# A change to a kernel

A Trainium2 kernel in raw Bass. Each change is traced through the code before it is run; then its result is given, and at the end why.

## The inputs

From the reference program:

~~~python
D_MODEL = 1024
BATCH = 1
SEQ = 512
DEPTH = 1
ATT_PATTERNS = ((128, 1), (512, 4), (2048, 16))
ATT_GROUPS = len(ATT_PATTERNS)
ATT_HEADS = 8
ATT_HEAD_DIM = 64
ATT_WIDTH = ATT_HEADS * ATT_HEAD_DIM
ATT_BLOCK = 128
RWKV_WIDTH = D_MODEL
RWKV_HEAD_DIM = 64
RWKV_HEADS = RWKV_WIDTH // RWKV_HEAD_DIM
DECAY_LORA = 64
AAA_LORA = 64
GATE_LORA = 160
D_FF = 2816
CONV_WIDTH = 3
N_BRANCHES = 2
ATT_IN = ATT_GROUPS * 3 * ATT_WIDTH
RWKV_IN = 3 * RWKV_WIDTH + DECAY_LORA + AAA_LORA + GATE_LORA
GATE_IN = N_BRANCHES * D_MODEL
N_IN = ATT_IN + RWKV_IN + GATE_IN
RMS_EPS = 1e-6
GN_EPS = 64e-5
CHUNK = 64
Q_BLOCK = 128
MLA_HEADS = 8
MLA_NOPE = 64
MLA_ROPE = 32
MLA_QK = MLA_NOPE + MLA_ROPE
MLA_V = 64
Q_LORA = 256
KV_LORA = 128
ROPE_BASE = 10000.0
CA_HEADS = 8
CA_HEAD_DIM = 64
LEFT_CHUNKS = 8
BAND = (LEFT_CHUNKS + 1) * CHUNK
MAX_REL = 256
MLA_WIDTH = MLA_HEADS * MLA_V
CA_WIDTH = CA_HEADS * CA_HEAD_DIM
N_GROUPS = 4
EXPERTS_PER_GROUP = 8
TOP_K = 2
EXPERT_FF = 256
def setup_inputs(seed=0):
    out = dict(first_inputs(seed))
    for name, value in second_inputs(seed + 1).items():
        if name != "x":
            out[name + "_2"] = value
    return out
def setup_inputs(seed=0):
    import zlib
    import numpy as np
    out = dict(_drawn_inputs(seed))
    spreads = {}
    factors = {'norm1_w': 2.967,
     'b_gate': 4.536,
     'w2': 7.34,
     'a0': 4.233,
     'k_k': 4.53,
     'k_a': 3.9,
     'lnx_w': 4.505,
     'lnx_b': 7.19,
     'conv_b': 3.769,
     'g_mix_2': 4.79,
     'g_q_2': 8.0,
     'g_kv_2': 8.0,
     'b_rg_2': 18.691,
     'b_re_2': 17.972,
     'g_final_2': 7.793,
     'g_ffn_2': 5.404}
    for name, (base, spread) in spreads.items():
        noise = np.random.default_rng([zlib.crc32(name.encode()), seed]).standard_normal(out[name].shape)
        drawn = base * np.exp(spread * noise) if base else spread * noise
        out[name] = __import__('jax').numpy.asarray(drawn.astype(out[name].dtype))
    for name, factor in factors.items():
        out[name] = (out[name] * factor).astype(out[name].dtype)
    return out
~~~

## The kernel

This version passes the check below. Parts that the changes do not touch are left out, as marked.

~~~python
from contextlib import ExitStack
import numpy as np
import concourse.bass as bass
from concourse import mybir
F32 = mybir.dt.float32
F32R = mybir.dt.float32r
I32 = mybir.dt.int32
ACT = mybir.ActivationFunctionType
ALU = mybir.AluOpType
AX = mybir.AxisListType
P = 128
T = 512
D = 1024
KT = D // P
# ... lines 15 to 22 left out
NEG = -1e30
# ... lines 24 to 34 left out
def shape_constants():
    p = np.arange(P)[:, None]
    parts = []
    at = {}
    def add(name, a):
        at[name] = (sum(x.shape[1] for x in parts), a.shape[1])
        parts.append(np.ascontiguousarray(a, dtype=np.float32))
# ... lines 42 to 94 left out
    if engine in PRODUCTS[i][1]:
# ... lines 96 to 101 left out
        self.eng, self.sem, self.n, self.off = eng, sem, 0, 0
# ... lines 103 to 106 left out
    def done(self, ins):
        self.eng.wait_ge(self.sem, self(ins))
def build(nc, a, stop=99):
    with ExitStack() as ctx:
        offset_of = {}
        def sb(name, shape, dt=F32):
            offset_of[name] = -(-nc.sbuf_base // 32) * 32
            return ctx.enter_context(nc.sbuf_tensor(name, shape, dt))
        def sem(name):
            return ctx.enter_context(nc.semaphore(name))
# ... lines 117 to 120 left out
        small = sb("small", [P, 160])
        hT = sb("hT", [P, KT, T])[:, :, :]
        arena = sb("arena", [P, 37888])
        ps = ctx.enter_context(nc.psum_tensor("ps", [P, 8, 512], F32))
        def area(at, *dims):
            n = int(np.prod(dims))
            v = arena[:, at:at + n]
            if len(dims) == 1:
                return v
            if len(dims) == 2:
                return v.rearrange("p (a b) -> p a b", b=dims[1])
            return v.rearrange("p (a b c) -> p a b c", b=dims[1], c=dims[2])
# ... lines 133 to 137 left out
        ident, ones, headones, eye64 = cst("ident"), cst("ones"), cst("headones"), cst("eye64")
        ACC = area(36608, 5, 256)
# ... lines 140 to 153 left out
        QK = area(0, 24, T)
        VT = area(12288, 4, 1536)
        masks = area(18432, 1792)
        near, every4, every16 = masks[:, 0:256], masks[:, 256:768], masks[:, 768:1280]
# ... lines 158 to 162 left out
        H_HIGH = rounded("h_high", offset_of["arena"] + 19456 * 4, KT, T)
        H1_HIGH = rounded("h1_high", offset_of["arena"] + 24320 * 4, KT, T)
        W1_HIGH = rounded("w1_high", offset_of["arena"] + 20224 * 4, 2, SLOT)
        H_LOW = rounded("h_low", offset_of["hT"], KT, T)
# ... lines 167 to 173 left out
        QA, KA = area(6656, 8, T), area(10752, 8, T)
        VA = area(14848, 4, T)
        QB, KB, VB = area(16896, 4, T), area(18944, 4, T), area(20992, 4, T)
# ... lines 177 to 184 stand in the diff
        ANG = area(31232, 4, T)
        BROW = area(33280, 640)
        merged2, gate2 = area(6656, KT, T), area(4096, 2, T)
# ... lines 188 to 195 left out
        C2S = small[:, 88:96]
        mod2 = small[:, 96:144]
# ... lines 198 to 200 left out
        SEL, F1, F2 = [area(15136 + 128 * i_, 4, 32) for i_ in range(3)]
        RK, RM = area(15520, 4, 32), area(15648, 4, 34)
        NRD, SINK = area(15844, 4), area(15848, 12)
        IDX = area(15796, 8).bitcast(mybir.dt.uint32)
        WGT, ROW0, RANK2, RANK_IN, WGT_IN = [area(15804 + 8 * i_, 8) for i_ in range(5)]
# ... lines 206 to 213 stand in the diff
        RSTD = sb("rstd", [P, T])[:, :]
        full = [sem(f"full{i}") for i in range(R)]
        half_done = sem("half_done")
        freed = {"A": sem("freed_by_act"), "D": sem("freed_by_dve")}
        act_link, dve_link, pool_link = sem("act_link"), sem("dve_link"), sem("pool_link")
# ... lines 219 to 229 left out
        stepped, state_ready = sem("stepped"), sem("state_ready")
        y_made, mean_made, var_made, g_made = sem("y_made"), sem("mean_made"), sem("var_made"), sem("g_made")
# ... lines 232 to 240 stand in the diff
        silu_c, got_bias, got_pos, got_router = sem("silu_c"), sem("got_bias"), sem("got_positions"), sem("got_router")
        bias_row, bias_out = sem("bias_row"), sem("bias_out")
# ... lines 243 to 265 left out
        def full_value(m):
            up0, up1 = FIRST["up"], FIRST["up"] + 22
            ups = sum(1 for x in range(up0, min(m, up1 - 1) + 1) if x % R == m % R)
# ... lines 269 to 273 left out
        def bc(v, n):
            return v.unsqueeze(2).broadcast_to([v.shape[0], v.shape[1], n])
        def rep(v, n):
# ... lines 277 to 316 stand in the diff
            for src, dst in ((a["consts"][:, 0:CONST_AT["near"][0]], const[:]), (a["cols"], cols[:])):
                sp.dma_start(dst, src).then_inc(got_const, 16)
            xv = a["x"].rearrange("(k p) t -> p k t", p=P)
            n = [0]
            def load(src, parts=P):
                m = n[0]
                n[0] += 1
                if m >= R:
                    sp.wait_ge(half_done, 2 * (m - R) + 2)
                size = src.shape[1] * src.shape[2]
                dst = ring[0:parts, m % R, 0:size].rearrange("p (k c) -> p k c", c=src.shape[2])
                sp.dma_start(dst, src).then_inc(full[m % R], 16)
            def wcols(w, c0, nc_=256):
                return w.rearrange("(k p) c -> p k c", p=P)[:, :, c0:c0 + nc_]
            for j in range(8):
                load(wcols(a["w_ada"], j * 256))
                if j == 1:
                    sp.dma_start(x_in, xv).then_inc(got_x, 16)
            sp.dma_start(W2A2[0:64, :], a["w2"]).then_inc(got_lora, 16)
            sp.dma_start(W2A2[64:128, :], a["a2"]).then_inc(got_lora, 16)
            def load_ada(step):
                for i in ADA_STEPS[step]:
                    if i >= 2:
                        sp.wait_ge(ada_used, i - 1)
                    name, j = ("w_ada", 8 + i // 2) if i < 32 else ("w_ada_2", (i - 32) // 2)
                    rows = a[name].rearrange("(k p) c -> p k c", p=P)[:, i % 2 * 4:i % 2 * 4 + 4]
                    sp.dma_start(ADA_TILE[i % 2], rows[:, :, j * 256:j * 256 + 256]).then_inc(ada_full[i % 2], 16)
# ... lines 344 to 355 left out
            sp.wait_ge(made, 8 * len(PRODUCTS))
            sp.wait_ge(emptD, 4 * PER_QUAD["D"])
            sp.wait_ge(emptA, 4 * PER_QUAD["A"])
            sp.dma_start(G2[:, 0, :], a["g2"][0:128, :]).then_inc(got_g2, 16)
            sp.dma_start(G2[0:32, 1, :], a["g2"][128:160, :]).then_inc(got_g2, 16)
# ... lines 361 to 368 left out
            for i, c0 in enumerate(AFTER):
                load_ada(20 + i)
                load(wcols(a["w_in"], c0))
                if i == 3:
                    sp.wait_ge(half_done, 2 * FIRST["qk"])
                    sp.dma_start(masks, a["consts"][:, CONST_AT["near"][0]:CONST_AT["near"][0] + 1792]).then_inc(got_masks, 16)
            for g in range(4):
                load(wcols(a["w_att_out"], g * 256))
            if stop < 4:
                return
# ... lines 379 to 385 stand in the diff
            def up_load(m, j):
                for g in range(2):
                    dst = ring[:, m % R, :].rearrange("p (g k c) -> p g k c", g=2, c=P)[:, g]
                    sp.dma_start(dst, upv[:, g, :, j]).then_inc(full[m % R], 8 * 2)
            with sp.Fori(0, 5) as i:
                for j in range(R):
                    m = first + j
                    sp.wait_ge(half_done, i * (2 * R) + (2 * (m - R) + 2))
                    up_load(m, bass.ds(i * (R * P) + j * P, P))
            for j in range(20, 22):
                m = first + j
                sp.wait_ge(half_done, 2 * (m - R) + 2)
# ... lines 398 to 427 left out
            sp.wait_ge(half_done, 2 * n[0])
            sp.wait_ge(rounds_ready, 1)
            rounds = sp.value_load(NRD[0:1, 0:1].bitcast(I32), min_val=1, max_val=T // SLOTS)
            with sp.Fori(0, rounds) as r:
                with sp.Fori(0, 8) as i:
                    for j in range(2):
                        pair = r * 16 + i * 2 + j
                        for part, w, c_ in ((0, gv, 256), (1, uv, 256), (2, wd, D)):
                            sp.wait_ge(*((gu_done, pair * 2 + 1), (gu_done, pair * 2 + 2), (down_made, pair + 1))[part])
# ... lines 437 to 444 left out
        def _(pe):
# ... lines 446 to 451 left out
            def half(m, hf, bank, rhs, width=P, kts=KT, out=None, start=True, stop=True, inc=1, cols_=256, slot_=None):
                w = ring[:, m % R, 0:kts * cols_].rearrange("p (k c) -> p k c", c=cols_)
                dst = ps[0:width, bank, :] if out is None else out
                for k in range(kts):
                    mm = pe.matmul(dst, w[:, k, hf * P:hf * P + width], rhs(k),
                                   start=(start and k == 0), stop=(stop and k == kts - 1))
                mm.then_inc(half_done, inc)
# ... lines 459 to 727 left out
            def token_major(phase, count):
                drain_psum(pe, phase)
                for t in range(count):
                    wl, wh = split_slot()
                    for hf in range(2):
                        hh = 2 * t + hf
                        alternate(phase, hh)
                        for tt in range(2):
                            tok = (2 * hf + tt) * P
                            for k in range(KT):
                                for i_, (w_, x_) in enumerate(((wh, H_LOW), (wl, H1_HIGH), (wh, H1_HIGH))):
                                    mm = pe.matmul(ps[:, hh % 4, tt * 256:tt * 256 + 256], x_[:, k, tok:tok + P],
                                                   w_[:, k, :], start=(k == 0 and i_ == 0), stop=(k == KT - 1 and i_ == 2))
# ... lines 741 to 744 left out
            for g in range(4):
# ... lines 746 to 749 left out
                        pe.wait_ge(freed["A"], BEFORE["at_gate"]["A"] + i - 3)
                    split_half(wl, wh, hf, i % 4)
# ... lines 752 to 819 stand in the diff
            for t in range(4):
                m = slot()
                for hf in range(2):
# ... lines 823 to 825 left out
                    half(m, hf, hh % 4, lambda k: merged[:, k, :])
# ... lines 827 to 852 left out
            for mm_ in range(4):
                for part, kts in enumerate((8, 8, 6)):
# ... lines 855 to 859 left out
                    for hf in range(2):
# ... lines 861 to 863 left out
                        for k in range(kts):
                            kt = part * 8 + k
# ... lines 866 to 900 left out
            pe.matmul(ps[:, 7, :], ones, LSQ[:, 2, :], start=True, stop=True).then_inc(lat_sum, 1)
# ... lines 902 to 904 left out
            for h in range(8):
                m = slot()
                for hf in range(2):
                    alternate("lat2", o)
                    half(m, hf, o % 4, lambda k: QL[:, k, :], width=96, kts=2)
# ... lines 910 to 915 left out
                    pe.matmul(ps[0:64, o % 4, :], w[:, hf * 64:hf * 64 + 64], KV, start=True, stop=True).then_inc(half_done, 1)
                    o += 1
# ... lines 918 to 927 stand in the diff
            for t in range(4):
                m = slot()
                for hf in range(2):
# ... lines 931 to 933 left out
                    half(m, hf, hh % 4, lambda k: merged2[:, k, :])
# ... lines 935 to 972 left out
            with pe.Fori(0, rounds) as r:
                with pe.Fori(0, 8) as i:
                    for j in range(2):
                        pair = r * 16 + i * 2 + j
                        loaded = r * 256 + i * 32 + (j * 16 + 16)
                        pe.wait_ge(xe_ready, pair * 2 + 2)
# ... lines 979 to 1015 left out
        def _(act):
# ... lines 1017 to 1031 left out
            for i, (dst, rows) in enumerate(((LOW, P), (GLO, P), (GLO2, 32))):
                act.wait_ge(half_done, 2 * FIRST["lora"] + (1, 2, 4)[i])
                act.activation(dst[0:rows], ps[0:rows, i, :], ACT.Identity,
                               scale=OMU[0:rows, 24 + i:25 + i], bias=ZERO[0:rows]).then_inc(scaled, 1)
# ... lines 1036 to 1048 left out
            for q in range(4):
# ... lines 1050 to 1058 left out
                def scale_own(i):
# ... lines 1060 to 1062 left out
                    act.activation(tmp[hf][part], ps[:, (q * 6 + i) % 4, :], ACT.Identity,
                                   scale=OMU[:, o:o + 1], bias=ZERO).then_inc(scaled, 1)
# ... lines 1065 to 1110 left out
            def gate_copy(i):
                act.wait_ge(half_done, 2 * FIRST["rw_out"] + i + 1)
                act.activation(merged[:, i, :], ps[:, GATE_BANKS[i % 2], :], ACT.Identity,
                               bias=col("b_gate", 8 + i)).then_inc(freed["A"], 1)
# ... lines 1115 to 1124 left out
            def gates(phase):
                for g in range(4):
                    for hf in range(2):
# ... lines 1128 to 1133 left out
                        act.activation(gate2[:, i % 2, :], ps[:, i % 2, :], ACT.Sigmoid, bias=ZERO).then_inc(freed["A"], 1)
# ... lines 1135 to 1139 left out
            for k in range(KT):
                act.activation(H1_HIGH[:, k, :], hT[:, k, :], ACT.Copy).then_inc(h1_high, 1)
            def cast_weights(i):
# ... lines 1143 to 1148 left out
                act.activation(W1_HIGH[:, m % 2, :], ring[:, m % R, :], ACT.Copy).then_inc(w1_high, 1)
# ... lines 1150 to 1154 left out
            for i in range(12):
                act.wait_ge(half_done, 2 * FIRST["qk"] + 2 * i + 1)
                act.activation(QK[:, 2 * i, :], ps[:, 2 * i % 4, :], ACT.Copy).then_inc(freed["A"], 1)
                cast_weights(i + 2)
            for i in range(6):
                act.wait_ge(half_done, 2 * FIRST["v"] + 2 * i + 1)
                act.activation(VT[:, 0:2, i * 256:i * 256 + 256], ps[:, 2 * i % 4, :].rearrange("p (a b) -> p a b", b=256),
                               ACT.Copy).then_inc(freed["A"], 1)
                cast_weights(i + 14)
            for i in range(8):
                act.wait_ge(half_done, 2 * FIRST["at_gate"] + i + 1)
                if i == 0:
                    act.wait_ge(ada_used, ADA_TILES)
                act.activation(att_gate[:, i, :], ps[:, i % 4, :], ACT.Sigmoid, bias=col("b_gate", i)).then_inc(freed["A"], 1)
# ... lines 1169 to 1184 stand in the diff
                        g = turn_n[0]
# ... lines 1186 to 1207 stand in the diff
            act.wait_ge(half_done, 2 * FIRST["up"])
            norm_squares(1, xT)
            norm_root(1)
            up_first = FIRST["up"]
            def weights_high(j, i=0):
                m = up_first + j
                act.wait_ge(full[m % R], full_value(m) + 32 * i)
                act.activation(W_HIGH[:, j % 2, :], ring[:, m % R, :], ACT.Copy).then_inc(w_high, 1)
            def down_weights_high(d):
# ... lines 1217 to 1220 left out
                act.activation(W_HIGH[:, d % 2, 0:size], ring[:, m % R, 0:size], ACT.Copy).then_inc(w_high, 1)
            weights_high(0)
            weights_high(1)
            for k in range(KT):
                act.wait_ge(h_piece, k + 1)
                act.activation(H_HIGH[:, k, :], hT[:, k, :], ACT.Copy).then_inc(h_high, 1)
# ... lines 1227 to 1229 left out
            def up_scale(jj, hb, cb):
                for g in range(2):
# ... lines 1232 to 1234 left out
                    act.activation(cvt[jj % 2][g], ps[:, (2 * jj + g) % 4, :], ACT.Identity,
                                   scale=up_col(2, g, jj, cb), bias=up_col(3, g, jj, cb)).then_inc(convd, 1)
# ... lines 1237 to 1269 left out
            act.activation(ANG[:, 0:2, :], ANG[:, 0:2, :], ACT.Sin, bias=ZERO).then_inc(rotated, 1)
            def psum_out(phase, o, dst, src, v):
                act.wait_ge(half_done, 2 * FIRST[phase] + v)
                act.activation(dst, src, ACT.Copy).then_inc(freed["A"], 1)
# ... lines 1274 to 1286 left out
            lg.done(act.activation(LRT[:, 0, :], ps[:, 6, :], ACT.Ln, scale=1.0 / 256, bias=EPSC))
            lg.done(act.activation(LRT[:, 1, :], ps[:, 7, :], ACT.Ln, scale=1.0 / 128, bias=EPSC))
            act.activation(LRT, LRT, ACT.Exp, scale=-0.5, bias=ZERO).then_inc(lat_root, 2)
            for o in range(0, 16, 2):
                psum_out("lat2", o, QA[0:96, o // 2, :], ps[0:96, o % 4, :], o + 1)
            for o in range(16, 24, 2):
                psum_out("lat2", o, KA[0:64, o - 16, :], ps[0:64, o % 4, :], o + 1)
# ... lines 1294 to 1301 stand in the diff
            act.wait_ge(half_done, 2 * FIRST["moe"])
            norm_squares(4, xT)
# ... lines 1304 to 1307 left out
            act.activation(rt_e, rt_e, ACT.Exp).then_inc(route_exp, 1)
            for g in range(8):
                act.wait_ge(h2_made, g + 1)
                act.activation(H2T[:, g // 2, g % 2 * 512:g % 2 * 512 + 512], ps[:, 4 + g % 2, :], ACT.Copy).then_inc(h2_ready, 1)
            act.activation(SINK[:, 0:1], ZERO, ACT.Copy).then_inc(copied["A"], 1)
            for b in range(2):
                act.activation(SINK[:, 2 + b:3 + b], ZERO, ACT.Copy).then_inc(y_stored[b], 16)
# ... lines 1315 to 1317 left out
            def tokens(value, par, hf):
                act.wait_ge(gathered, value)
                act.activation(XE[:, par, 4 * hf:4 * hf + 4].rearrange("p k s -> p (k s)"), ps[:, hf, :], ACT.Copy).then_inc(xe_ready, 1)
            tokens(1, 0, 0)
            tokens(2, 0, 1)
            with act.Fori(0, rounds) as r:
                with act.Fori(0, 8) as i:
                    for j in range(2):
                        pair = r * 16 + i * 2 + j
                        act.wait_ge(gu_done, pair * 2 + 3)
# ... lines 1328 to 1330 left out
                        act.wait_ge(down_made, pair + 2)
                        act.wait_ge(y_stored[j], r * 128 + i * 16 + 16)
                        act.activation(YO[:, j, 0:512], ps[:, 4, :], ACT.Copy).then_inc(copied["A"], 1)
                        act.wait_ge(copied["A"], pair + 2)
                        act.wait_ge(copied["D"], pair + 2)
# ... lines 1336 to 1342 left out
        def _(pool):
# ... lines 1344 to 1346 left out
            for q in range(4):
                for li, b in enumerate(LEVELS):
                    for s in range(2):
# ... lines 1350 to 1355 left out
                        pool.tensor_tensor(chunks(dst), chunks(tmp[s][5]), rep(cst(f"level{b}"), NCH), ALU.mult).then_inc(maskp, 1)
# ... lines 1357 to 1404 left out
        def _(dve):
            lk = Link(dve, dve_link)
            tt, ts, stt = dve.tensor_tensor, dve.tensor_scalar, dve.scalar_tensor_tensor
# ... lines 1408 to 1415 left out
            def add_rows(j, w, c, first):
                if first and j >= 5:
                    dve.wait_ge(columned, j - 4)
                for k in range(len(c)):
                    if first and k == 0:
                        ins = ts(ACC[:, j % 5, :], w[:, 0, :], c[0], None, ALU.mult)
                    else:
                        ins = stt(ACC[:, j % 5, :], w[:, k, :], c[k], ACC[:, j % 5, :], ALU.mult, ALU.add)
# ... lines 1424 to 1440 left out
            def norm_apply(k_norm, src, g, shift, dst, scaled_=False):
                if not scaled_:
                    norm_scale(k_norm, src, dst)
                for k in range(KT):
                    if shift is None:
                        ins = ts(dst[:, k, :], dst[:, k, :], g[:, k:k + 1], None, ALU.mult)
                    else:
                        ins = ts(dst[:, k, :], dst[:, k, :], g[:, k:k + 1], shift[:, k:k + 1], ALU.mult, ALU.add)
# ... lines 1449 to 1591 left out
            for i in range(8):
# ... lines 1593 to 1595 left out
                for k in range(2 * i - 4, 2 * i - 2) if 2 <= i < 6 else ():
                    dve.wait_ge(h1_high, k + 1)
                    tt(H_LOW[:, k, :], hT[:, k, :], H1_HIGH[:, k, :].bitcast(F32), ALU.subtract).then_inc(h1_low, 1)
# ... lines 1599 to 1611 left out
            for i in range(12):
                dve.wait_ge(half_done, 2 * FIRST["qk"] + 2 * i + 2)
                dve.tensor_copy(QK[:, 2 * i + 1, :], ps[:, (2 * i + 1) % 4, :]).then_inc(freed["D"], 1)
                low_weights(i + 2)
                ada_rest(24 + i)
            for i in range(6):
                dve.wait_ge(half_done, 2 * FIRST["v"] + 2 * i + 2)
                dve.tensor_copy(VT[:, 2:4, i * 256:i * 256 + 256],
# ... lines 1620 to 1622 left out
            for i in range(20, 22):
                low_weights(i)
# ... lines 1625 to 1674 stand in the diff
                lk.done(tt(att_gate[:, i, :], ps[:, i % 4, :], att_gate[:, i, :], ALU.mult))
                tt(merged[:, i, :], merged[:, i, :], att_gate[:, i, :], ALU.add).then_inc(freed["D"], 1)
# ... lines 1677 to 1690 left out
            for k in range(KT):
                ts(hT[:, k, :], hT[:, k, :], GAIN[:, k:k + 1], mod[:, 24 + k:25 + k], ALU.mult, ALU.add).then_inc(h_piece, 1)
            for k in range(KT):
                dve.wait_ge(h_high, k + 1)
                ins = tt(H_LOW[:, k, :], hT[:, k, :], H_HIGH[:, k, :].bitcast(F32), ALU.subtract)
            ins.then_inc(normed, 1)
            D0, H0 = BEFORE["up"]["D"], 2 * FIRST["up"]
            def up_slot(jj, cb, lbase):
                for g in range(2):
                    dst, bank = cvt[jj % 2][g], (2 * jj + g) % 4
                    dve.wait_ge(convd, 2 * cb(jj) + (g + 1) if isinstance(cb(jj), int) else cb(jj) * 2 + (g + 1))
                    stt(dst[:, 1:T], ps[:, bank, 0:T - 1], up_col(1, g, jj, cb), dst[:, 1:T], ALU.mult, ALU.add).then_inc(dve_link, 1)
                    dve.wait_ge(dve_link, lbase(g + 1))
                    stt(dst[:, 2:T], ps[:, bank, 0:T - 2], up_col(0, g, jj, cb), dst[:, 2:T], ALU.mult, ALU.add).then_inc(freed["D"], 1)
# ... lines 1705 to 1712 left out
                tt(val, sil[:, jj % 2, :], cvt[jj % 2][1], ALU.mult).then_inc(dve_link, 1)
                dve.wait_ge(dve_link, lbase(3))
                dve.tensor_copy(high, val).then_inc(dve_link, 1)
                dve.wait_ge(dve_link, lbase(4))
# ... lines 1717 to 1740 left out
            PI_ = float(np.nextafter(np.float32(np.pi), np.float32(0)))
            lk.done(dve.tensor_copy(ANG[:, 2, :], ANG[:, 3, :].bitcast(I32)))
            lk.done(ts(ANG[:, 2, :], ANG[:, 2, :], cst("freq"), None, ALU.mult))
            for i_, quarter in enumerate((0.0, 0.25)):
# ... lines 1745 to 1751 left out
                ins = ts(o_, o_, -PI_, None, ALU.max)
                if i_ == 0:
                    lk.done(ins)
                else:
                    ins.then_inc(angled, 1)
# ... lines 1757 to 1783 left out
            lk.done(dve.tensor_copy(KA[r], rep(KR[r], 8)))
            for h in range(8):
# ... lines 1786 to 1789 left out
                lk.done(tt(QA[r, h, :], QA[r, h, :], COS[r], ALU.mult))
                lk.done(tt(QA[r, h, :], QA[r, h, :], ROT[r, h % 2, :], ALU.add))
            for o in range(17, 24, 2):
                psum_out("lat2", KA[0:64, o - 16, :], ps[0:64, o % 4, :], o + 1)
            for o in (25, 27):
# ... lines 1795 to 1802 stand in the diff
            gain(mod2, 1, col("g_ffn_2", 0, 8))
            norm_apply(4, xT, GAIN, mod2[:, 24:32], hT)
# ... lines 1805 to 1808 left out
            lk.done(tt(RL, ps[:, 7, 0:144].rearrange("p (t c) -> p t c", c=36), rep(BRT, 4), ALU.add))
            LG, LE = RL[:, :, 0:4], RL[:, :, 4:36]
            red = lambda o_, i_, op: lk.done(dve.tensor_reduce(o_, i_, AX.X, op))
# ... lines 1812 to 1882 left out
            with dve.Fori(0, rounds) as r:
# ... lines 1884 to 1890 left out
                with dve.Fori(0, 8) as i:
                    for j in range(2):
                        pair = r * 16 + i * 2 + j
# ... lines 1894 to 1969 left out
~~~

## The check

Each version is built for the chip and then run in the instruction-level simulator with its race detector on. The run must end, and the outputs must be finite and agree with the reference within bounds. A version can fail by a data race, a semaphore race, a deadlock, NaN or inf, wrong values, a read of memory that it has not written, or a refusal by the build. The simulator fills memory that was never written with NaN and refuses most reads of bytes that still belong to an earlier tile. The race detector takes semaphore waits and drains, with what follows from them, as order. Queue order serves between TensorE's matmuls and transposes, except in the row-tile case below; on another engine it does not order a compute instruction's write after an earlier compute instruction's read, whatever the distance. It also counts as data races, when nothing orders them, two engines on one PSUM bank and 32-partition quadrant, reads included; two matmuls from different row tiles of one tiling mode into one bank and quadrant; and two Pool instructions in which different Q7 cores both read or both write the same 16 partitions, the cores being counted from each operand's start partition. A wait on an engine's compute instruction covers its earlier compute instructions. Most reads of SBUF or PSUM bytes last written under another tensor's name are refused, padding included.

## Change 1, to the kernel above

~~~diff
--- before.py
+++ after.py
@@ -177,8 +177,9 @@
         BT = area(23040, 8, T)
         CH = area(27136, T)
         COS, SIN = area(27648, T), area(28160, T)
-        PROB2 = ([area(28672 + i * T, T) for i in range(2)], [area(at, T) for at in (29696, 36352)],
-                 [area(30208 + i * T, T) for i in range(2)])
+        PROB2 = [[area(28672 + (2 * i + e) * T, T) for e in range(2)] for i in range(2)]
+        PROBT2 = [[area(at, T) for at in (30720, 35328)], [area(at, T) for at in (35840, 36352)]]
+        DIAG, ONORM = area(37376, 2, P), area(37632, P)
         OA, OB = area(31232, 4, T), area(33280, 4, T)
         LSQ, LRT = area(35328, 3, T), area(36864, 2, T)
         ROT = area(35328, 2, T)
@@ -206,8 +207,9 @@
         GY, GX = area(16384, 8, D), area(24576, 4, D)
         EXPERT_W = [ring[:, i, :] for i in range(R)] + [area(28672 + i * SLOT, SLOT) for i in range(2)]
         EPSC, GNC, ZERO, ONE, ZSINK = [small[:, i:i + 1] for i in range(5)]
-        NM, DEN, RD = small[:, 6:8], small[:, 8:10], small[:, 10:12]
-        PK = small[:, 12:20].rearrange("p (a b) -> p a b", b=4)
+        NM, DEN = [small[:, at:at + 4].rearrange("p (a b) -> p a b", b=2) for at in (6, 10)]
+        RD = small[:, 14:16]
+        PK = small[:, 144:160].rearrange("p (a b c) -> p a b c", b=2, c=4)
         OMU, OKA, GAIN = small[:, 20:47], small[:, 48:56], small[:, 56:64]
         PLS = [small[:, 64:72], small[:, 72:80]]
         ZERO8 = small[:, 80:88]
@@ -232,9 +234,8 @@
         y_added, centred, y_sq, y_root, y_final = [sem(n) for n in (
             "y_added", "centred", "y_squared", "y_rooted", "y_final")]
         gate_ready = sem("gate_ready")
-        scored, masked, peaked, probbed, turned, turnedS, weighed, outed, oturned, oready, recipd = [sem(n) for n in (
-            "scored", "masked", "peaked", "probbed", "turned", "turned_copied", "weighed", "outed",
-            "out_turned", "out_ready", "reciprocal_ready")]
+        scored, masked, peaked, probbed, turned, turnedS, weighed, outed, diag_made = [sem(n) for n in (
+            "scored", "masked", "peaked", "probbed", "turned", "turned_copied", "weighed", "outed", "diagonal_made")]
         h_piece, h_high, w_high, w_low = [sem(n) for n in ("h_piece", "h_high_made", "weights_high_made", "weights_low_made")]
         h1_high, h1_low, w_split, w1_high = [sem(n) for n in ("h1_high_made", "h1_low_made", "weights_split", "weights_cast")]
         convd, silud, hidd = sem("conv_scaled"), sem("silu_ready"), sem("hidden_ready")
@@ -277,40 +278,48 @@
             return v.unsqueeze(1).broadcast_to([v.shape[0], n, v.shape[1]])
         def chunks(v):
             return v.rearrange("p (c k) -> p c k", k=C)
-        units = [(qt, h) for qt in (3, 2, 1, 0) for h in range(8)]
-        PROB1 = ([area(20224 + i * 1280, 1280) for i in range(2)], [area(22784 + i * 1280, 1280) for i in range(2)],
-                 [area(25344 + i * T, T) for i in range(2)])
-        OT1 = area(26368, 4, T)
-        def parts1(unit, i):
-            qt, h = unit
-            r = slice(h % 2 * 64, h % 2 * 64 + 64)
-            k0 = max(0, qt - 1) * P
-            scores, vals, maskl = [], [], []
+        pairs = [(qt, hp) for qt in (3, 2, 1, 0) for hp in range(4)]
+        PROB1 = [[area(20224 + (2 * i + e) * 1280, 1280) for e in range(2)] for i in range(2)]
+        hflat = hT.rearrange("p k t -> p (k t)")
+        PROBT1 = [[area(25344 + e * 1280, 1280) for e in range(2)], [hflat[:, e * 1280:(e + 1) * 1280] for e in range(2)]]
+        OT1 = [hflat[:, 2560 + k * T:2560 + k * T + T] for k in range(3)] + [area(27904, T)]
+        def parts1(pair, i):
+            qt, hp = pair
+            offs, n_, maskl, vals = [], [], [], [[], []]
             for g in range(3):
-                lo, hi = (k0 if g == 0 else 0), (qt + 1) * P
-                qT, kT = QK[r, g * 8 + h // 2, qt * P:qt * P + P], QK[r, g * 8 + 4 + h // 2, lo:hi]
-                scores.append((g, [(qT, kT)], g, hi - lo))
-                m = near[:, 256 - (hi - lo):256] if g == 0 else (every4, every16)[g - 1][:, 384 - qt * P:T]
-                maskl.append(m)
-                vals += [VT[:, kt, g * T + h * 64:g * T + h * 64 + 64] for kt in range(lo // P, hi // P)]
-            return {"scores": scores, "tiles": len(vals), "values": vals, "masks": maskl,
-                    "out": slice(h * 64, h * 64 + 64), "scale": 0.125}
-        def parts_mla(unit, i):
-            qt, h = unit
+                lo, hi = (max(0, qt - 1) * P if g == 0 else 0), (qt + 1) * P
+                offs.append(sum(n_))
+                n_.append(hi - lo)
+                maskl.append(near[:, 256 - (hi - lo):256] if g == 0 else (every4, every16)[g - 1][:, 384 - qt * P:T])
+                for e in range(2):
+                    h = 2 * hp + e
+                    vals[e] += [VT[:, kt, g * T + h * 64:g * T + h * 64 + 64] for kt in range(lo // P, hi // P)]
+            scores = []
+            for g, e, bank, at in ((0, 0, 4, 0), (1, 1, 1, 0), (0, 1, 4, 256), (1, 0, 0, 0), (2, 1, 3, 0), (2, 0, 2, 0)):
+                r = slice(e * 64, e * 64 + 64)
+                q_ = QK[r, g * 8 + hp, qt * P:qt * P + P]
+                k_ = QK[r, g * 8 + 4 + hp, (qt + 1) * P - n_[g]:(qt + 1) * P]
+                scores.append((e, g, q_, k_, ps[:, bank, at:at + n_[g]], offs[g], maskl[g]))
+            return {"scores": scores, "ahead": 1, "bank_read": (3, 2, 3, 4, 5, 6), "tiles": len(vals[0]), "values": vals, "scale": 0.125}
+        def parts_mla(pair, i):
+            qt, hp = pair
             n_ = (qt + 1) * P
-            return {"scores": [(0, [(QA[0:96, h, qt * P:n_], KA[0:96, h, 0:n_])], i % 2, n_)], "tiles": qt + 1,
-                    "values": [VA[:, kt, h * 64:h * 64 + 64] for kt in range(qt + 1)],
-                    "masks": [CH[:, 384 - qt * P:T]], "out": slice(h * 64, h * 64 + 64), "scale": 96 ** -0.5}
-        def parts_band(unit, i):
-            qt, h = unit
-            n_, r = (qt + 1) * P, slice(h % 2 * 64, h % 2 * 64 + 64)
-            return {"scores": [(0, [(QB[r, h // 2, qt * P:n_], KB[r, h // 2, 0:n_])], i % 2, n_)], "tiles": qt + 1,
-                    "values": [VB[:, kt, h * 64:h * 64 + 64] for kt in range(qt + 1)],
-                    "masks": [BT[:, h, 384 - qt * P:T]], "out": slice(h * 64, h * 64 + 64), "scale": 0.125}
-        TURNED = []
-        for parts_, us_ in ((parts1, units), (parts_mla, units), (parts_band, units)):
-            for i_, u_ in enumerate(us_):
-                TURNED.append((TURNED[-1] if TURNED else 0) + -(-parts_(u_, i_)["tiles"] // 4))
+            scores = [(e, 0, QA[0:96, 2 * hp + e, qt * P:n_], KA[0:96, 2 * hp + e, 0:n_], ps[:, i % 2 * 2 + e, 0:n_], 0,
+                       CH[:, 384 - qt * P:T]) for e in range(2)]
+            vals = [[VA[:, kt, (2 * hp + e) * 64:(2 * hp + e) * 64 + 64] for kt in range(qt + 1)] for e in range(2)]
+            return {"scores": scores, "ahead": 2, "bank_read": (1, 2), "tiles": qt + 1, "values": vals, "scale": 96 ** -0.5}
+        def parts_band(pair, i):
+            qt, hp = pair
+            n_ = (qt + 1) * P
+            scores = [(e, 0, QB[e * 64:e * 64 + 64, hp, qt * P:n_], KB[e * 64:e * 64 + 64, hp, 0:n_], ps[:, i % 2 * 2 + e, 0:n_], 0,
+                       BT[:, 2 * hp + e, 384 - qt * P:T]) for e in range(2)]
+            vals = [[VB[:, kt, (2 * hp + e) * 64:(2 * hp + e) * 64 + 64] for kt in range(qt + 1)] for e in range(2)]
+            return {"scores": scores, "ahead": 2, "bank_read": (1, 2), "tiles": qt + 1, "values": vals, "scale": 0.125}
+        TURNED, SCORED = [0], [0]
+        for parts_ in (parts1, parts_mla, parts_band):
+            for i_, u_ in enumerate(pairs):
+                TURNED.append(TURNED[-1] + 2 * -(-parts_(u_, i_)["tiles"] // 4))
+                SCORED.append(SCORED[-1] + len(parts_(u_, i_)["scores"]))
         block = ctx.enter_context(nc.Block())
         @block.sync
         def _(sp):
@@ -379,7 +388,7 @@
             for g in range(4):
                 load(wcols(a["w_o"], g * 256))
                 if g == 0:
-                    sp.wait_ge(scored, len(units))
+                    sp.wait_ge(scored, SCORED[len(pairs)])
                     sp.dma_start(xT, xv).then_inc(got_x1, 16)
             upv = a["w_up"].rearrange("(k p) (g c) -> p g k c", p=P, g=2)
             first = n[0]
@@ -752,68 +761,62 @@
                 if g < 2:
                     columns_of(40 + g)
             drain_psum(pe, "at_out")
-            def attend(u0, us, parts_of, s_banks):
+            def attend(u0, parts_of, prob, probT):
                 def scores(i):
-                    if i >= s_banks:
-                        pe.wait_ge(masked, u0 + i - s_banks + 1)
-                    bank = 0
-                    for q_, ks, bk, n_ in parts_of(us[i], i)["scores"]:
-                        for t_, (l, x) in enumerate(ks):
-                            mm = pe.matmul(ps[:, bk, 0:n_], l, x, start=(t_ == 0), stop=(t_ == len(ks) - 1))
-                    mm.then_inc(scored, 1)
+                    pt = parts_of(pairs[i], i)
+                    for x, (e, g, q_, k_, out, at, mask) in enumerate(pt["scores"]):
+                        if i >= pt["ahead"]:
+                            pe.wait_ge(masked, SCORED[u0 + i - pt["ahead"]] + pt["bank_read"][x])
+                        if x == 2:
+                            pe.wait_ge(scored, SCORED[u0 + i] + 1)
+                        pe.matmul(out, q_, k_, start=True, stop=True).then_inc(scored, 1)
                 def turn(i):
-                    n_ = parts_of(us[i], i)["tiles"]
-                    pe.wait_ge(probbed, u0 + i + 1)
-                    for t_ in range(n_):
-                        if t_ % 4 == 0:
-                            g = turn_n[0]
-                            turn_n[0] += 1
-                            if g >= 2:
-                                pe.wait_ge(turnedS, g - 1)
-                        mm = pe.transpose(ps[:, 4 + g % 2, t_ % 4 * P:t_ % 4 * P + P],
-                                          prob[(u0 + i) % 2][:, t_ * P:t_ * P + P], ident)
-                        if t_ % 4 == 3 or t_ == n_ - 1:
-                            mm.then_inc(turned, 1)
+                    n_ = parts_of(pairs[i], i)["tiles"]
+                    for e in range(2):
+                        pe.wait_ge(probbed, 2 * (u0 + i) + e + 1)
+                        for t_ in range(n_):
+                            if t_ % 4 == 0:
+                                g = turn_n[0]
+                                turn_n[0] += 1
+                                if g >= 2:
+                                    pe.wait_ge(turnedS, g - 1)
+                            mm = pe.transpose(ps[:, 5 + g % 2, t_ % 4 * P:t_ % 4 * P + P],
+                                              prob[i % 2][e][:, t_ * P:t_ * P + P], ident)
+                            if t_ % 4 == 3 or t_ == n_ - 1:
+                                mm.then_inc(turned, 1)
                 def weigh(i):
                     u = u0 + i
-                    pe.wait_ge(turnedS, TURNED[u])
-                    if u >= 2:
-                        pe.wait_ge(outed, u - 1)
-                    vs = parts_of(us[i], i)["values"]
-                    for t_, v in enumerate(vs):
-                        mm = pe.matmul(ps[:, 6 + u % 2, 0:64], probT[u % 2][:, t_ * P:t_ * P + P], v,
-                                       start=(t_ == 0), stop=(t_ == len(vs) - 1))
+                    vs = parts_of(pairs[i], i)["values"]
+                    pe.wait_ge(turnedS, TURNED[u + 1])
+                    if u >= 1:
+                        pe.wait_ge(outed, u)
+                    n_ = len(vs[0])
+                    for t_ in range(n_):
+                        for e in range(2):
+                            pe.matmul(ps[e * 64:e * 64 + 64, 7, 0:P], vs[e][t_], probT[i % 2][e][:, t_ * P:t_ * P + P],
+                                      start=(t_ == 0), stop=(t_ == n_ - 1))
+                    pe.wait_ge(diag_made, u + 1)
+                    for e in range(2):
+                        mm = pe.matmul(ps[e * 64:e * 64 + 64, 7, P:2 * P], ones[:, 0:64], DIAG[:, e, :], start=True, stop=True)
                     mm.then_inc(weighed, 1)
-                def turn_out(i):
-                    w = (u0 + i) // 8
-                    pe.wait_ge(outed, u0 + i + 1)
-                    if w >= 1:
-                        pe.wait_ge(oready, w)
-                    for t_ in range(4):
-                        mm = pe.transpose(ps[:, 3, t_ * P:t_ * P + P], otok[w % 2][:, t_ * P:t_ * P + P], ident)
-                    mm.then_inc(oturned, 1)
                 scores(0)
-                for i in range(len(us)):
-                    if i + 1 < len(us):
+                for i in range(len(pairs)):
+                    if i + 1 < len(pairs):
                         scores(i + 1)
                     if i >= 1:
                         weigh(i - 1)
                     turn(i)
-                    if i >= 1 and (i - 1) % 8 == 7:
-                        turn_out(i - 1)
-                weigh(len(us) - 1)
-                turn_out(len(us) - 1)
+                weigh(len(pairs) - 1)
             turn_n = [0]
-            prob, probT, otok = PROB1
-            attend(0, units, parts1, 1)
-            pe.wait_ge(oready, 4)
+            attend(0, parts1, PROB1, PROBT1)
+            pe.wait_ge(outed, 16)
             for g in range(4):
                 m = slot()
                 for hf in range(2):
                     i = 2 * g + hf
                     if i >= 4:
                         pe.wait_ge(freed["D"], BEFORE["at_out"]["D"] + i - 3)
-                    half(m, hf, i % 4, lambda k: OT1[:, k, :], kts=4)
+                    half(m, hf, i % 4, lambda k: OT1[k], kts=4)
             if stop < 4:
                 return
             drain_psum(pe, "w_o")
@@ -918,10 +921,9 @@
             token_slots("lat2", o, 2, lambda k: KV, 1)
             drain_psum(pe, "mla_out")
             pe.wait_ge(band_ready, 1)
-            prob, probT, otok = PROB2
-            attend(32, units, parts_mla, 2)
-            attend(64, units, parts_band, 2)
-            pe.wait_ge(oready, 12)
+            attend(16, parts_mla, PROB2, PROBT2)
+            attend(32, parts_band, PROB2, PROBT2)
+            pe.wait_ge(outed, 48)
             gated_projection("mla_out", lambda k: OA[:, k, :], 4)
             gated_projection("band_out", lambda k: OB[:, k, :], 4)
             drain_psum(pe, "w_out2")
@@ -1169,16 +1171,17 @@
                 if i % 2 == 0:
                     cast_weights(i // 2 + 20)
             turn_n = [0]
-            def attend(u0, us, parts_of, prob, probT, OT):
-                def exps(i):
+            def attend(u0, parts_of, prob, probT):
+                def exp(i, e):
                     u = u0 + i
+                    pt = parts_of(pairs[i], i)
                     act.wait_ge(peaked, u + 1)
-                    n_ = parts_of(us[i], i)["tiles"] * P
-                    act.activation(prob[u % 2][:, 0:n_], prob[u % 2][:, 0:n_], ACT.Exp, scale=parts_of(us[i], i)["scale"],
-                                   bias=NM[:, u % 2:u % 2 + 1], accum_out=DEN[:, u % 2:u % 2 + 1]).then_inc(probbed, 1)
-                def copies(i):
+                    p_ = prob[i % 2][e][:, 0:pt["tiles"] * P]
+                    act.activation(p_, p_, ACT.Exp, scale=pt["scale"], bias=NM[:, i % 2, e:e + 1],
+                                   accum_out=DEN[:, i % 2, e:e + 1]).then_inc(probbed, 1)
+                def copies(i, e):
                     u = u0 + i
-                    n_ = parts_of(us[i], i)["tiles"]
+                    n_ = parts_of(pairs[i], i)["tiles"]
                     if u >= 2:
                         act.wait_ge(weighed, u - 1)
                     for t_ in range(0, n_, 4):
@@ -1186,22 +1189,16 @@
                         turn_n[0] += 1
                         k = min(4, n_ - t_)
                         act.wait_ge(turned, g + 1)
-                        act.activation(probT[u % 2][:, t_ * P:(t_ + k) * P], ps[:, 4 + g % 2, 0:k * P], ACT.Copy).then_inc(turnedS, 1)
-                def out_copy(i):
-                    w = (u0 + i) // 8
-                    act.wait_ge(oturned, w + 1)
-                    qt = us[i][0]
-                    act.activation(OT[:, :, qt * P:qt * P + P], ps[:, 3, :].rearrange("p (a b) -> p a b", b=P),
-                                   ACT.Copy).then_inc(oready, 1)
-                exps(0)
-                for i in range(len(us)):
-                    if i + 1 < len(us):
-                        exps(i + 1)
-                    copies(i)
-                    if i % 8 == 0 and i:
-                        out_copy(i - 1)
-                out_copy(len(us) - 1)
-            attend(0, units, parts1, PROB1[0], PROB1[1], OT1)
+                        act.activation(probT[i % 2][e][:, t_ * P:(t_ + k) * P], ps[:, 5 + g % 2, 0:k * P],
+                                       ACT.Copy).then_inc(turnedS, 1)
+                exp(0, 0)
+                exp(0, 1)
+                for i in range(len(pairs)):
+                    for e in range(2):
+                        if i + 1 < len(pairs):
+                            exp(i + 1, e)
+                        copies(i, e)
+            attend(0, parts1, PROB1, PROBT1)
             if stop < 4:
                 return
             act.wait_ge(freed["D"], BEFORE["up"]["D"])
@@ -1294,8 +1291,8 @@
             for o in (24, 26):
                 c, hf = divmod(o - 24, 2)
                 psum_out("lat2", o, VA[:, 2 * hf:2 * hf + 2, c * 256:c * 256 + 256], tok2(ps[:, o % 4, :]), o + 1)
-            attend(32, units, parts_mla, PROB2[0], PROB2[1], OA)
-            attend(64, units, parts_band, PROB2[0], PROB2[1], OB)
+            attend(16, parts_mla, PROB2, PROBT2)
+            attend(32, parts_band, PROB2, PROBT2)
             gates("mla_out")
             gates("band_out")
             act.wait_ge(freed["D"], BEFORE["moe"]["D"])
@@ -1625,50 +1622,42 @@
             dve.wait_ge(columned, ADA_TILES // 2)
             lk.done(tt(mod[:, 16:48], ps[:, 6, 0:32], col("b_ada", 16, 32), ALU.add))
             lk.done(tt(mod2, ps[:, 6, 32:80], col("b_ada_2", 0, 48), ALU.add))
-            def attend(u0, us, parts_of, prob, otok):
+            def attend(u0, parts_of, prob, OT):
                 def peaks(i):
                     u = u0 + i
-                    pt = parts_of(us[i], i)
-                    dve.wait_ge(scored, u + 1)
-                    if u >= 2:
-                        dve.wait_ge(turned, TURNED[u - 2])
-                    o = 0
-                    for g, (_, _, bk, n_) in enumerate(pt["scores"]):
-                        ins = dve.tensor_tensor_reduce(out=prob[u % 2][:, o:o + n_], in0=ps[:, bk, 0:n_], in1=pt["masks"][g],
-                                                       scale=1.0, scalar=NEG, op0=ALU.add, op1=ALU.max,
-                                                       accum_out=PK[:, u % 2, g:g + 1])
-                        o += n_
-                        if g == len(pt["scores"]) - 1:
-                            ins.then_inc(masked, 1)
-                        else:
-                            lk(ins)
-                    dve.wait_ge(masked, u + 1)
-                    if len(pt["scores"]) > 1:
-                        dve.wait_ge(dve_link, lk.n)
-                    lk.done(dve.tensor_reduce(PK[:, u % 2, 3:4], PK[:, u % 2, 0:len(pt["scores"])], AX.X, ALU.max))
-                    ts(NM[:, u % 2:u % 2 + 1], PK[:, u % 2, 3:4], -pt["scale"], None, ALU.mult).then_inc(peaked, 1)
+                    pt = parts_of(pairs[i], i)
+                    if i >= 2:
+                        dve.wait_ge(turned, TURNED[u - 1])
+                    for x, (e, g, _, _, out, at, mask) in enumerate(pt["scores"]):
+                        dve.wait_ge(scored, SCORED[u] + pt["bank_read"][x])
+                        dve.tensor_tensor_reduce(out=prob[i % 2][e][:, at:at + mask.shape[1]], in0=out, in1=mask,
+                                                 scale=1.0, scalar=NEG, op0=ALU.add, op1=ALU.max,
+                                                 accum_out=PK[:, i % 2, e, g:g + 1]).then_inc(masked, 1)
+                    dve.wait_ge(masked, SCORED[u + 1])
+                    peak = PK[:, i % 2, :, 0]
+                    if len(pt["scores"]) > 2:
+                        peak = PK[:, i % 2, :, 3]
+                        lk.done(dve.tensor_reduce(peak, PK[:, i % 2, :, 0:3], AX.X, ALU.max))
+                    ts(NM[:, i % 2, :], peak, -pt["scale"], None, ALU.mult).then_inc(peaked, 1)
                 def denominators(i):
-                    u = u0 + i
-                    dve.wait_ge(probbed, u + 1)
-                    lk.done(dve.reciprocal(RD[:, u % 2:u % 2 + 1], DEN[:, u % 2:u % 2 + 1]))
+                    dve.wait_ge(probbed, 2 * (u0 + i) + 2)
+                    lk.done(dve.reciprocal(RD, DEN[:, i % 2, :]))
+                    tt(DIAG, rep(ident, 2), bc(RD, P), ALU.mult).then_inc(diag_made, 1)
                 def outs(i):
-                    u = u0 + i
-                    w = u // 8
-                    pt = parts_of(us[i], i)
-                    dve.wait_ge(weighed, u + 1)
-                    if i % 8 == 0 and w >= 2:
-                        dve.wait_ge(oturned, w - 1)
-                    ts(otok[w % 2][:, pt["out"]], ps[:, 6 + u % 2, 0:64], RD[:, u % 2:u % 2 + 1], None, ALU.mult).then_inc(outed, 1)
+                    qt, hp = pairs[i]
+                    dve.wait_ge(weighed, u0 + i + 1)
+                    lk.done(dve.tensor_copy(ONORM, ps[:, 7, P:2 * P]))
+                    tt(OT[hp][:, qt * P:qt * P + P], ps[:, 7, 0:P], ONORM, ALU.mult).then_inc(outed, 1)
                 peaks(0)
-                for i in range(len(us)):
-                    if i + 1 < len(us):
+                for i in range(len(pairs)):
+                    if i + 1 < len(pairs):
                         peaks(i + 1)
                     if i >= 1:
                         outs(i - 1)
                     denominators(i)
-                outs(len(us) - 1)
+                outs(len(pairs) - 1)
             dve.wait_ge(got_masks, 16)
-            attend(0, units, parts1, PROB1[0], PROB1[2])
+            attend(0, parts1, PROB1, OT1)
             dve.wait_ge(freed["A"], BEFORE["at_out"]["A"])
             for i in range(8):
                 dve.wait_ge(half_done, 2 * FIRST["at_out"] + i + 1)
@@ -1795,8 +1784,8 @@
                 c, hf = divmod(o - 24, 2)
                 psum_out("lat2", VA[:, 2 * hf:2 * hf + 2, c * 256:c * 256 + 256], tok2(ps[:, o % 4, :]), o + 1)
             ts(ONE, ZERO, 1.0, None, ALU.add).then_inc(band_ready, 1)
-            attend(32, units, parts_mla, PROB2[0], PROB2[2])
-            attend(64, units, parts_band, PROB2[0], PROB2[2])
+            attend(16, parts_mla, PROB2, [OA[:, k, :] for k in range(4)])
+            attend(32, parts_band, PROB2, [OB[:, k, :] for k in range(4)])
             gated("mla_out", True, gate2, merged2)
             gated("band_out", False, gate2, merged2)
             residual("w_out2", mod2[:, 16:24])
~~~

### Trace

1. Hunks in order.
- Buffers: `PROB2` becomes 2×2 areas at 28672..30720, `PROBT2` sits at 30720, 35328, 35840 and 36352, `DIAG` at 37376 (256 words), `ONORM` at 37632 (128 words).
- `small`: `NM` 6:10, `DEN` 10:14, `RD` 14:16, `PK` 144:160.
- Semaphores: `oturned`, `oready` and `recipd` go, `diag_made` comes.
- Units become 16 `pairs`. `PROB1` is 2×2×1280 from 20224, `PROBT1` lies at 25344 and in `hT`, `OT1` in `hT` and at 27904. New score banks, and `TURNED` and `SCORED` as prefix sums starting at 0.
- SP: the `xT` load waits on `scored >= SCORED[16]`.
- PE `attend`: scores in banks 0-4, transposes in banks 5/6, output and a `DIAG` matmul in bank 7, `turn_out` removed.
- ACT `attend`: `exp` and `copies` per head, `out_copy` removed.
- DVE `attend`: per-score waits, `DIAG`, `ONORM`, direct writes into `OT`.

2. Space. `PROB1` ends at 20224+5120=25344, `PROBT1[0]` at 27904, `OT1[3]` at 28416. In `hT` (4096 words) 2560+1536=4096 fits exactly. `ONORM` ends at 37760, under 37888. `PK` ends at 160, the width of `small`. The largest tile count, qt=3, is 2+4+4=10 tiles, 1280 columns, which fits. All in bounds.

3. Counts for `parts1`: six scores a pair, so `SCORED` runs 0, 6, 12 and `SCORED[16]`=96, which PE reaches. `TURNED` grows by 2·ceil(10/4)=6 for qt=3, and `turn` makes three groups a head, six a pair. They agree.

4. Row tiles. e=0 operands start at partition 0, e=1 at 64, so these are different row tiles. The list is x0 (e0, bank 4, column 0), x1 (e1, bank 1), x2 (e1, bank 4, column 256), x3 (e0, bank 0), x4 (e1, bank 3), x5 (e0, bank 2). Do x0 and x2 meet unordered in bank 4? `if x == 2: pe.wait_ge(scored, SCORED[u0 + i] + 1)` waits for x0 to complete. For the next pair, x0 waits `masked >= SCORED[u]+3`, which follows DVE's read of x2 and so x2's write. Closed by those two waits.

5. PE against DVE on bank 4. `bank_read` is (3,2,3,4,5,6). DVE's x0 waits `scored >= 3`, so both bank-4 matmuls are complete before DVE reads. Pair 1's x0 and x2 wait `masked >= 3`, after both bank-4 reads. x1 waits 2, x3 waits 4, x4 5, x5 6, each the count of its own bank's reader. For mla and band, `ahead` 2 and banks `i % 2 * 2 + e` give one bank per head. At u0=16, i=0 has no wait, but `drain_psum` and `band_ready` precede it. At u0=32, `weigh(15)` of mla follows `turnedS`, hence `probbed`, `peaked` and `masked` of pair 31, so banks 0-3 have been read.

6. Banks 5/6. Group g waits `turnedS >= g-1`, the copy of group g-2 from the same bank. Bank 6 also holds the ada columns that DVE reads with `lk.done(tt(mod2, ps[:, 6, 32:80], ...))` before `peaks(0)`, and the transposes follow `probbed`, which follows `peaked`. Ordered.

7. Deadlock in the new interleave. ACT runs exp(0,0), exp(0,1), exp(1,0), copies(0,0), exp(1,1), copies(0,1). PE runs scores(0), scores(1), turn(0), scores(2), weigh(0), turn(1). DVE runs peaks(0), peaks(1), denominators(0), peaks(2), outs(0), denominators(1). `peaked` 2 needs scores(1) only. peaks(2) needs `turned >= TURNED[1]`=6 and scores(2), which needs `masked` from peaks(1). weigh(0) needs `diag_made` 1, made before peaks(2). No cycle. `probbed` increments stay in the order (0,0), (0,1), (1,0), (1,1), matching `2*(u0+i)+e+1`.

8. Bank 7. The value matmuls write partitions 0:64 and 64:128, two quadrants each. The Trainium skill, "PSUM — Partial Sum Buffer", states that groups in different quadrants of one bank are independent, and that a first matmul clears bits, not data. The `DIAG` matmuls with `start=True` come after both groups end, so columns 0:128 keep their sums. All use K=128 from partition 0, one row tile. `ones[:, 0:64]` times diag(RD) puts RD[q] in column q, the right scale for the transposed output. weigh(u) waits `outed >= u`, covering both DVE reads. `outs` reads one PSUM input per instruction, which is legal.

9. `DIAG`, `RD`, `ONORM` reuse. denominators(1) writes `DIAG` after outs(0), which waited `weighed >= 1`. The `reciprocal` into `RD` for pair 1 follows the `DIAG` multiply of pair 0 on DVE, and `lk.done` in peaks(2) and outs(0) waits on later DVE instructions, covering it. outs(1) rewrites `ONORM` after outs(0) read it, with `lk.done(dve.reciprocal(...))` between. At the last trip, outs(14), denominators(15), outs(15) keep the same pattern. At the start of band, peaks(0) waits on `masked`, a DVE instruction. `DIAG` overlaps `ACC` (36608..37888) and `LRT` (36864..37888). DVE has waited `columned >= ADA_TILES // 2` before the first attend, and the readers of `LRT` are left out.

10. `NM` and `DEN`. peaks(2) writes `NM[:, 0, :]` after `turned >= TURNED[1]`, which follows both exps of pair 0. exp(2,e) writes `DEN[:, 0, e]` after `peaked >= 3`, which comes after denominators(0) on DVE. At the start of band (u=32, i=0) there is no `turned` wait, but outs(15) waited `weighed >= 32`, after all of mla's transposes. Nothing is open here.

11. Names. `H_LOW = rounded("h_low", offset_of["hT"], KT, T)` is a second tensor on the bytes of `hT`. Before attention DVE writes all of it in `tt(H_LOW[:, k, :], hT[:, k, :], H1_HIGH...)` for k=0..7. Who writes `PROBT1[1]` under `hT` before it is read? `copies` writes columns 0..tiles·128 and weigh reads the same range. `OT1[hp]` gets all four qt blocks before `outed >= 16`. Is the write after the last `H_LOW` read ordered? The at_gate matmuls read it, and scores follow them on PE, so `turned` and `weighed` cover them. `PROB1` overlays `W1_HIGH` and is written before it is read, as are the later `hT` slices. The definition of `rounded` is left out.

12. `PROBT2[0][1]` at 35328 and `PROBT2[1][0]` at 35840 overlay `ROT`. DVE's last `ROT` read is `lk.done`, then `band_ready`, then PE, then `turned`, then the ACT copy. Ordered. `OA` overlays `ANG` and is written after `weighed`. copies(i) overwriting `probT[i % 2]` waits `weighed >= u-1`, pair u-2. u0 is even, so the parity holds.

13. Removed waits. `oready` and `oturned` give way to `outed >= 16` and `outed >= 48`, which DVE reaches. These also free bank 7 and, by the chain, banks 0-3. ACT no longer ends with `out_copy`, and its next printed step waits on `freed["D"]`. The SP load of `xT` waits for the last score as before, and the address of `xT` is left out.

14. Weighing. No printed line gives a certain fault. The riskiest new access is the pair of matmuls from two row tiles into bank 4, closed by `pe.wait_ge(scored, SCORED[u0 + i] + 1)` and the `bank_read` values of 3. Next come the fp32 writes into `hT` over `h_low` and `DIAG` over `ACC`, which rest partly on omitted lines. The forecast is a pass, with a build refusal over the aliased bytes or a race on those overlays as the remaining risks.

Verdict before the run: it passes the check (chance of passing: 66 in 100).

### Result

The version passed the check. It also gave the right result on a Trainium2 chip.

## Why change 1 passed

A near version failed with a data race:

~~~text
PsumBankConflict: PSUM bank conflict (core 0): PE WRITE(ps) and the earlier DVE READ(ps) both use PSUM bank 4, partitions 0-31, and nothing orders them: the earlier instruction is DVE instruction #781 and engine PE is only synchronized with DVE instructions through #778.
[cut]
~~~

From that version to this one (the hunks that bear on the fault; 2 others are left out):

~~~diff
--- before.py
+++ after.py
@@ -296,10 +296,10 @@
                     vals[e] += [VT[:, kt, g * T + h * 64:g * T + h * 64 + 64] for kt in range(lo // P, hi // P)]
             scores = []
-            for g, e, bank, at in ((0, 0, 4, 0), (1, 1, 1, 0), (1, 0, 0, 0), (2, 1, 3, 0), (2, 0, 2, 0), (0, 1, 4, 256)):
+            for g, e, bank, at in ((0, 0, 4, 0), (1, 1, 1, 0), (0, 1, 4, 256), (1, 0, 0, 0), (2, 1, 3, 0), (2, 0, 2, 0)):
                 r = slice(e * 64, e * 64 + 64)
                 q_ = QK[r, g * 8 + hp, qt * P:qt * P + P]
                 k_ = QK[r, g * 8 + 4 + hp, (qt + 1) * P - n_[g]:(qt + 1) * P]
                 scores.append((e, g, q_, k_, ps[:, bank, at:at + n_[g]], offs[g], maskl[g]))
-            return {"scores": scores, "ahead": 1, "tiles": len(vals[0]), "values": vals, "scale": 0.125}
+            return {"scores": scores, "ahead": 1, "bank_read": (3, 2, 3, 4, 5, 6), "tiles": len(vals[0]), "values": vals, "scale": 0.125}
         def parts_mla(pair, i):
             qt, hp = pair
@@ -767,6 +767,6 @@
                     for x, (e, g, q_, k_, out, at, mask) in enumerate(pt["scores"]):
                         if i >= pt["ahead"]:
-                            pe.wait_ge(masked, SCORED[u0 + i - pt["ahead"]] + x + 1)
-                        if x == 5:
+                            pe.wait_ge(masked, SCORED[u0 + i - pt["ahead"]] + pt["bank_read"][x])
+                        if x == 2:
                             pe.wait_ge(scored, SCORED[u0 + i] + 1)
                         pe.matmul(out, q_, k_, start=True, stop=True).then_inc(scored, 1)
@@ -1630,5 +1630,5 @@
                         dve.wait_ge(turned, TURNED[u - 1])
                     for x, (e, g, _, _, out, at, mask) in enumerate(pt["scores"]):
-                        dve.wait_ge(scored, SCORED[u] + x + 1)
+                        dve.wait_ge(scored, SCORED[u] + pt["bank_read"][x])
                         dve.tensor_tensor_reduce(out=prob[i % 2][e][:, at:at + mask.shape[1]], in0=out, in1=mask,
                                                  scale=1.0, scalar=NEG, op0=ALU.add, op1=ALU.max,
~~~

The weak place is PSUM bank 4, which holds two score blocks per `parts1` pair, at columns 0 and 256. The rule comes from the message and from the Trainium skill, "PSUM — Partial Sum Buffer", and the two agree: two engines on one bank and quadrant must be ordered, even on disjoint columns.

In the near version `(0, 1, 4, 256)` stood last and both engines waited `+ x + 1`. DVE read columns from 0 after one `scored` increment, while PE still had to write from column 256. In pair 0 no `masked` wait orders that write. This is likely the pair in the message, which puts the read at #781 and PE's synchronization at #778. A second gap in those lines (not run alone): the next pair's first matmul waited for one `masked` increment, while bank 4's last read was the sixth.

Here that entry is third and `"bank_read": (3, 2, 3, 4, 5, 6)`. `dve.wait_ge(scored, SCORED[u] + pt["bank_read"][x])` holds the first read until both bank-4 matmuls have completed. The `masked` wait with the same 3 holds the next pair's writes until both reads are done. The wait between the two row tiles, now under `if x == 2`, stood in the near version under `if x == 5` and ordered only PE against PE.

The trace in hindsight. Step 5 decided it: it tested PE against DVE on bank 4 in both directions with the value 3. Step 4 closed the row-tile pair, a wait that the failing version also had, so step 14's first-named line alone was not the protection. Step 5 covered only i=0 at u0=16; i=1 has no `masked` wait either and follows the same `drain_psum` and `band_ready`.

Steps 9, 11 and 13 rested on left-out lines: the later readers of `LRT`, `rounded`, `split_half`, the address of `xT`. Step 12's last `ROT` read is printed. The pass settles step 14's doubts: the build accepted the writes into `hT` over `h_low`, and no race was reported on `DIAG` over `ACC`.

To carry over. When a change packs two matmul outputs into one PSUM bank and quadrant at different columns, check that the first read waits for the last write into that bank, or that the later write waits for that read, and that the next trip's first write waits for its last read. A wait counted per output is not enough.
